# A change to a kernel

A Trainium2 kernel in Tile. Each change is traced through the code before it is run; then its result is given, and at the end why.

## The inputs

From the reference program:

~~~python
D_MODEL = 1024
BATCH = 1
SEQ = 256
DEPTH = 1
DEC_BATCH = 1
DEC_SEQ = 1024
PAST_LEN = 128
N_GROUPS = 4
D_POOL = D_MODEL
D_CONV = D_MODEL
D_FNET = D_MODEL
G_POOL = D_POOL // N_GROUPS
G_FNET = D_FNET // N_GROUPS
POOL_WINDOWS = (2, 4, 8, 16)
CONV_WIDTH = 31
CONV_PAD = CONV_WIDTH // 2
D_FF = 4 * D_MODEL
D_PLE = 256
N_BRANCH = 3
D_IN = D_POOL + 2 * D_CONV + D_FNET + N_BRANCH * D_MODEL
SPLITS = (D_POOL, D_POOL + 2 * D_CONV, D_POOL + 2 * D_CONV + D_FNET)
EPS = 1e-6
kernel_name = "hybrid_pool_conv_fourier_encoder"
_first_inputs = setup_inputs
_narrow_inputs = setup_inputs
~~~

The reference program's inputs, by name, type and shape:

~~~text
x_prompt: float32 [1, 256, 1024]
x_sample: float32 [1, 1024, 1024]
p_prompt: float32 [1, 1, 256, 256]
p_sample: float32 [1, 1, 1024, 256]
norm_mix_g: float32 [1, 1024]
w_in: float32 [1, 1024, 7168]
b_gate: float32 [1, 3072]
pool_w: float32 [1, 4, 256, 256]
pool_scale: float32 [1, 1024]
conv_w: float32 [1, 31, 1024]
conv_b: float32 [1, 1024]
conv_ln_g: float32 [1, 1024]
conv_ln_b: float32 [1, 1024]
conv_out_w: float32 [1, 1024, 1024]
fnet_w: float32 [1, 4, 256, 256]
w_o: float32 [1, 1024, 1024]
norm_ff_g: float32 [1, 1024]
w_ff1: float32 [1, 1024, 4096]
w_ff2: float32 [1, 4096, 1024]
norm_ple_g: float32 [1, 1024]
w_ple_gate: float32 [1, 1024, 1024]
w_ple_proj: float32 [1, 256, 1024]
final_norm_g: float32 [1024]
~~~

## The kernel

This version passes the check below. Parts that the changes do not touch are left out, as marked.

~~~python
from collections import deque
import numpy as np
import concourse.bass as bass
import concourse.tile as tile
from concourse import mybir
F32 = mybir.dt.float32
F32R = mybir.dt.float32r
AF = mybir.ActivationFunctionType
ALU = mybir.AluOpType
P = 128
KT = 8
S = 1024
R = 256
T = S + R
SLOT = 1288
WIDE = 1328
GAP = 15
TAPS = 31
# ... lines 19 to 24 stand in the diff
V_GMIX, V_GFF, V_GPLE, V_GFIN, V_BG, V_PS, V_CB, V_LG, V_LB, V_CWT = 0, 8, 16, 24, 32, 56, 64, 72, 80, 88
NV = V_CWT + KT * TAPS
NEDGE = 4 * 40
NCONST = NV + P + 10 + 1 + 4 + NEDGE
class Weights:
    def __init__(self, nc, pool, units):
        self.nc, self.pool, self.units = nc, pool, units
        self.raw, self.split = {}, {}
        self.loaded = self.prepared = self.at = 0
    def load(self, upto, parts=1):
        todo = []
        while self.loaded < min(upto, len(self.units)):
            i = self.loaded
            if self.units[i][1] is not None:
                self.raw[i] = self.pool.tile([P, 1024], F32, tag="wr", bufs=2, name=f"wr{i}")
                for c in range(0, 1024, 1024 // parts):
                    cols = slice(c, c + 1024 // parts)
                    todo.append(lambda t=self.raw[i][:, cols], src=self.units[i][1][:, cols]:
                                self.nc.sync.dma_start(out=t, in_=src))
# ... lines 44 to 53 left out
    def prepare_parts(self, parts):
        raw = self.raw.pop(self.prepared)
        hi, lo = self.operands()
        for c in range(0, 1024, 1024 // parts):
            cols = slice(c, c + 1024 // parts)
# ... lines 59 to 62 left out
    def operands(self):
        i = self.prepared
        self.prepared += 1
        self.split[i] = tuple(self.pool.tile([P, 1024], F32R, tag=t, bufs=3, name=f"{t}{i}") for t in ("wh", "wl"))
        return self.split[i]
    def prepare(self, upto):
        nc = self.nc
        while self.prepared < min(upto, len(self.units)):
            i = self.prepared
            self.load(i + 1)
            raw = self.raw.pop(i)
            eng = self.units[i][0]
            hi, lo = self.operands()
            if eng in "dq":
                nc.vector.tensor_copy(out=hi, in_=raw)
            else:
                nc.scalar.activation(out=hi, in_=raw, func=AF.Copy)
            (nc.gpsimd if eng in "pq" else nc.vector).tensor_tensor(
                out=lo, in0=raw, in1=hi[:, :].bitcast(F32), op=ALU.subtract)
    def next(self, ahead=2, loads=3):
        i = self.at
        self.at += 1
        self.prepare(i + 1 + ahead)
        self.load(i + loads + ahead)
        return self.split.pop(i)
def trunk_tile(tc, nc, a):
    from contextlib import ExitStack
# ... lines 90 to 101 stand in the diff
    count = [0]
    def slot(tag, dt=F32, name="x"):
        count[0] += 1
        cols = WIDE if tag in "vc" else SLOT
        return bp.tile([P, cols], dt, tag=tag, bufs=BUFS[tag], name=f"{name}{count[0]}")
# ... lines 107 to 118 stand in the diff
    o = NV
    ident = cst[:, o:o + P]
    o += P
    mhalf = cst[:, o:o + 10]
    o += 10
    ones_col = cst[:, o:o + 1]
    o += 1
# ... lines 126 to 130 left out
    def vec(base, i):
        return cst[:, base + i:base + i + 1]
    bg = deque()
    def pump(budget):
        while bg and budget > 0:
            try:
                budget -= next(bg[0])
            except StopIteration:
# ... lines 139 to 150 stand in the diff
    TB = tuple((b, b, n) for b, n in NB)
    def mtile(ps, w, xs, wcs, blocks=TB, xo=0, first=True, last=True):
        for j, (x, wc) in enumerate(zip(xs, wcs)):
            passes(ps, w, x, wc, xo, blocks, first and j == 0, last and j == len(xs) - 1)
    def split(src, tag, name, cols=T, lo_tag=None, eng=dve):
        hi = slot(tag, dt=F32R, name=name + "h")
        lo = slot(lo_tag or tag, dt=F32R, name=name + "l")
# ... lines 158 to 163 stand in the diff
        for _ in token_sums(pc, ss, lo, hi):
            pass
        return rsqrt_of(pc, n)
    def token_sums(pc, ss, lo=0, hi=T):
        for j in range((hi - lo) // P):
            pe.matmul(pc[:, j:j + 1], ss[:, lo + j * P:lo + (j + 1) * P], ones_col, start=True, stop=True)
            yield
    def rsqrt_of(pc, n):
        count[0] += 1
        c = cp.tile([P, 10], F32, tag="cmp", bufs=2, name=f"cmp{count[0]}")
        r = cp.tile([P, 10], F32, tag="cmr", bufs=2, name=f"cmr{count[0]}")
        dve.tensor_scalar(out=c[:, :n], in0=pc[:, :n], scalar1=1.0 / 1024.0, scalar2=EPS,
                          op0=ALU.mult, op1=ALU.add)
        pool.tensor_tensor(out=r[:, :n], in0=c[:, :n], in1=mhalf[:, :n], op=ALU.pow)
        return r
    def token_rows(r, dst, lo=0, hi=T, by_dma=True):
        n = (hi - lo) // P
        if by_dma:
            ps = sm_psum()
            pe.matmul(ps[:n, :P], r[:, :n], ident, start=True, stop=True)
            count[0] += 1
            rt = cp.tile([10, P], F32, tag="cmt", bufs=1, name=f"cmt{count[0]}")
            act.activation(out=rt[:n, :], in_=ps[:n, :P], func=AF.Copy)
            d = dp.tile([1, T], F32, tag=f"rt{count[0]}", name=f"d_rt{count[0]}")
            sp.dma_start(out=d[:, lo:hi].rearrange("o (j p) -> (o j) p", p=P), in_=rt[:n, :])
            sp.dma_start(out=dst[:, lo:hi], in_=d[:, lo:hi].to_broadcast([P, hi - lo]))
            return
        for j0 in range(0, n, 4):
            ps = sm_psum()
            m = min(4, n - j0)
            for j in range(m):
                pe.matmul(ps[:, j * P:(j + 1) * P], r[:, j0 + j:j0 + j + 1].to_broadcast([P, P]), ident,
                          start=True, stop=True)
            act.activation(out=dst[:, lo + j0 * P:lo + (j0 + m) * P], in_=ps[:, :m * P], func=AF.Copy)
    def token_stat(ss, dst, by_dma=True):
        token_rows(token_rsqrt(ss), dst, by_dma=by_dma)
    def stat_steps(ss, dst, k0, k1):
        r = []
        return {k0: lambda: r.append(token_rsqrt(ss)), k1: lambda: token_rows(r[0], dst)}
    w_in = a["w_in"]
    folded = [spill(1024, "wf") for _ in range(8)]
    pool_in = [spill(2048, "wp") for _ in range(3)]
    w_fold = a["w_fold"]
    units = [("d", a["w_proj"][0]), ("d", a["w_proj"][1]), ("d", a["w_fnet"][0]), ("d", w_fold[0]), ("d", w_fold[1])]
    units += [("d", a["w_fnet"][1])] + [("p", w_fold[i]) for i in range(2, 6)] + [("q", w_fold[6]), ("q", w_fold[7])] + [(None, None)] * 2
    units += [("p", pool_in[g][:, n * 1024:(n + 1) * 1024]) for g in (2, 1, 0) for n in (1, 0)]
    units += [("a", w_in[24]), ("a", w_in[25])]
    units += [("a", folded[g]) for g in range(4)]
    units += [("a", a["w_sp"])]
    units += [("a", folded[4 + g]) for g in range(4)]
    for i in range(8):
        units += [("a", w_in[8 + i]), ("a", w_in[i])]
        if i < 7:
# ... lines 217 to 231 stand in the diff
        sp.dma_start(out=t[:, :1024], in_=a["w_pool"][b])
        return t
    PARTS = (slice(0, 512), slice(512, T)), (slice(0, T),)
    pt = []
    halves = W.load(1, 2)
    halves[0]()
    for k in range(2):
        t = slot("q", name="pT")
        for cols in PARTS[k]:
            sp.dma_start(out=t[:, cols], in_=a["pT"][k][:, cols])
        pt.append(t)
        if k == 0:
            halves[1]()
    W.load(2)
    F = []
    for k in range(KT):
        t = slot("F", name="xT")
        sp.dma_start(out=t[:, :T], in_=a["xT"][k])
        F.append(t)
    sp.dma_start(out=cst, in_=a["cst"])
    wpr = pool_raw(0, "s")
    W.load(4)
    rb = row_tile("rb")
    proj_d = spill(8 * T, "proj")
    ph, mw_t, mw_d, X = [], [], [], []
    ss = slot("c", name="ss")
    def square(k):
        if k == 0:
            act.activation(out=ss[:, :T], in_=F[k][:, :T], func=AF.Square)
        else:
            sq = slot("v", name="sq")
# ... lines 263 to 267 left out
    def proj(ps, w, i, k, between=None):
# ... lines 269 to 275 left out
        sp.dma_start(out=proj_d[:, i * T:(i + 1) * T], in_=prj.pop(i)[:, :T])
# ... lines 277 to 291 left out
        for src, h, l, n in ((pm_[:, :512], t[:, :512], t[:, 512:1024], 512),
                             (ps_[:4], mid[0][:4, g * 256:(g + 1) * 256], mid[1][:4, g * 256:(g + 1) * 256], 256)):
# ... lines 294 to 305 left out
    def fold_step(g, h, eng=act):
        w, m = W.next(0, 1), wp[g // 2]
        ps = mm_psum()
# ... lines 309 to 314 left out
        src = ps[:, :1024].rearrange("p (k n j) -> p n k j", n=2, k=4)
        cols = slice(h * 512, (h + 1) * 512)
# ... lines 317 to 332 left out
        sp.dma_start(out=pool_in[g].rearrange("p (n x) -> p n x", n=2)[:, :, cols],
                     in_=st[:, :1024].rearrange("p (n x) -> p n x", n=2))
# ... lines 335 to 338 left out
        hi = slot("R", dt=F32R, name="xnh")
        xnh.append(hi)
        return act.activation(out=hi[:, :T], in_=F[k][:, :T], func=AF.Copy)
    def xn_lo(k, eng=dve):
        lo = slot("R", dt=F32R, name="xnl")
# ... lines 344 to 346 left out
    E = mybir.EngineType
    with tc.manual_schedule(engines={E.PE, E.DVE, E.Activation, E.Pool}):
        steps = W.prepare_parts(2)
# ... lines 350 to 356 left out
        for _ in steps:
# ... lines 358 to 360 left out
        wp = [pool_slots(), None]
        W.prepare(2)
        w = W.next(0, 1)
        pss = [mm_psum(), mm_psum()]
        for k, blocks, inner in ((0, TB[:1], 1), (0, TB[1:], 1), (1, TB, 0)):
            (wh, wl), (xh, xl) = w, ph[k]
            order = [(j, n) for j in range(3) for n in range(2)]
            if not inner:
                order.sort(key=lambda jn: jn[1])
            for j, n in order:
                ww, xx = ((wh, xh), (wl, xh), (wh, xl))[j]
                wc = k * 512 + n * P
# ... lines 373 to 393 left out
        ps = proj_tile(4)
# ... lines 395 to 401 left out
        wp[1] = pool_slots()
# ... lines 403 to 406 left out
        ps = mm_psum()
# ... lines 408 to 410 left out
        ps = mm_psum()
# ... lines 412 to 472 left out
        last = xn_hi(7), xn_lo(7)
# ... lines 474 to 507 left out
    def pooled(i, u):
        win = 1 + i // 2
        e = edge[:, (win - 1) * 40:win * 40]
        s, lo, hi = u, 0, 1304
        bufs = [slot("c", name="w1"), slot("c", name="w2")]
# ... lines 513 to 523 left out
        for c0, c1, e0 in ((8, 16, 0), (1024, 1048, 8), (1288, 1296, 32)):
            dve.tensor_tensor(out=s[:, c0:c1], in0=s[:, c0:c1], in1=e[:, e0:e0 + c1 - c0], op=ALU.mult)
        r = bufs[win % 2]
        for c0, n, o0 in ((8, S, 0), (1040, R, S)):
# ... lines 528 to 532 left out
    def pair(xs, blocks=TB, between=()):
        between = dict(between)
        ws = [W.next(), W.next(1)]
        pss = [mm_psum(), mm_psum()]
        for k in range(len(xs) + 2):
            for n in range(2):
                j = k - 2 * n
                if 0 <= j < len(xs):
                    ins = passes(pss[n], ws[n], xs[j], K8[j], 0, blocks, j == 0, j == len(xs) - 1)
            if k in between:
                with tc.issue_after(ins.ins):
                    between[k]()
        return pss
    inside = {}
    def single():
        w = W.next()
        ps = mm_psum()
        for j in range(KT):
            ins = passes(ps, w, X[j], K8[j], 0, TB, j == 0, j == KT - 1)
            if j in inside:
                with tc.issue_after(ins.ins):
                    inside.pop(j)()
        return ps
    def up_evac(i, ps):
        u = slot("v", name="up")
        for c0, c1 in ((0, 8), (1032, 1040), (1296, 1304)):
# ... lines 559 to 564 left out
        ps = single()
# ... lines 566 to 570 left out
    Z = []
# ... lines 572 to 586 left out
    for i, ps in enumerate(pss_u):
# ... lines 588 to 592 left out
        ps = single()
# ... lines 594 to 611 left out
        for po, xo, n in blocks:
# ... lines 613 to 625 left out
        ps = mm_psum()
        mtile(ps, w, Z, K8, EB)
        u_evac(("e", g), ps, EB, EW)
    wh, wl = W.next()
    dve.tensor_copy(out=wh.rearrange("p (k j) -> p k j", k=KT)[:, :, 4:8],
                    in_=f32(wl.rearrange("p (k j) -> p k j", k=KT)[:, :, 0:4]))
    ps = mm_psum()
# ... lines 633 to 640 left out
        ps = mm_psum()
        mtile(ps, w, Z, K8, OB, xo=EW)
# ... lines 643 to 688 left out
    SW, waiting, free = [], deque(), []
    def swish_splits():
        while free and waiting:
            SW.append(split(C[waiting.popleft()], "R", "sw"))
            yield 1.4
    def layernorm():
# ... lines 695 to 703 left out
        ss = slot("v", name="lss")
        for i in range(8):
# ... lines 706 to 710 left out
            else:
                sq = slot("c", name="lsq")
# ... lines 713 to 715 left out
        rb = row_tile("rb")
# ... lines 717 to 719 left out
        for i in range(8):
# ... lines 721 to 728 left out
            waiting.append(i)
            yield from swish_splits()
    for i in range(8):
        pg = single()
# ... lines 733 to 737 left out
        for c0, c1 in ((0, 8), (520, 527), (655, HV), (HV, HV + 7), (HV + 519, HV + 527), (HV + 655, 2 * HV)):
# ... lines 739 to 755 left out
    def reload(d, tag="s", name="rl", cols=T, dt=F32):
        t = slot(tag, dt=dt, name=name)
        (pool if dt == F32R else sp).dma_start(out=t[:, :cols], in_=d)
        return t
    X = SW
    M = [None] * 8
# ... lines 762 to 795 left out
        for j, pair in enumerate(PAIRS):
# ... lines 797 to 814 left out
    def last_tokens(g, loc, ps):
# ... lines 816 to 826 left out
        last = loc["last"] = cp.tile([P, 8], F32, tag="last", bufs=2, name=f"last{count[0]}")
# ... lines 828 to 837 left out
        eng.tensor_tensor(out=y[:, :T], in0=y[:, :T], in1=gt[:, :T], op=ALU.mult)
# ... lines 839 to 842 left out
    def position_dft(m, loc):
        g, ct = divmod(m, 2)
        gt = reload(gate_d[16 + m])
        ps = mm_psum()
# ... lines 847 to 872 left out
        add = [loc[g]["last"][:, 4 * ct + n:4 * ct + n + 1] for n in range(4)]
# ... lines 874 to 886 left out
    steps = [("conv", 0), ("conv", 1)] + [("pool", 0), ("pool", 1)]
# ... lines 888 to 893 left out
    loc = [{} for _ in range(4)]
    ahead = deque(step_load(*s) for s in steps[:2])
    for n, (kind, m) in enumerate(steps):
        if n + 2 < len(steps):
            ahead.append(step_load(*steps[n + 2]))
        now = ahead.popleft()
        if kind == "pool":
            pool_out(m, *now)
            continue
# ... lines 903 to 907 left out
        if m == 7:
            first = channel_dft(0, loc[0])
            inside.update({0: lambda: (usp_load(), dft_load(0, "R")),
                           1: lambda: dft_load(1, "R"),
                           2: lambda: (dft_load(2, "R"), dft_load(3, "R"))})
            inside.update({k: lambda: next(first) for k in range(4, KT)})
        if m == 0:
            pss = pair(X)
# ... lines 916 to 922 stand in the diff
            pass
        dve.tensor_tensor(out=now[:, :T], in0=ps[:, :T], in1=now[:, :T], op=ALU.mult)
        gated.append((7, now))
        for g in range(3):
            if g < 2:
                m_load(g + 2)
            pos = [position_dft(2 * g + ct, loc) for ct in range(2)]
            chan = channel_dft(g + 1, loc[g + 1])
            for c in "0000C00C1C011C+1C111":
                if c == "+":
                    gate_mult(pool)
                    gate_add()
                else:
                    next(chan if c == "C" else pos[int(c)])
# ... lines 937 to 943 stand in the diff
                gate_add()
# ... lines 945 to 1064 stand in the diff
                             in_=proj_d.rearrange("p (k t) -> p k t", t=T)[:, 4 * h:4 * h + 4, S:T])
    with tc.manual_schedule(engines={E.PE, E.DVE, E.Activation, E.Pool}):
# ... lines 1067 to 1073 stand in the diff
            return t[:, (n % 4) * R:(n % 4 + 1) * R]
        def gate_a(n):
            t = quarter(tk, n)
            dve.tensor_tensor(out=t, in0=pss[n][:, :R], in1=rb2[:, S:T], op=ALU.mult)
            act.activation(out=t, in_=t, func=AF.Sigmoid)
        def gate_b(n):
            i = order[n]
            t = quarter(tk, n)
            h = H[i][:, S:T]
            dve.tensor_tensor(out=t, in0=t, in1=quarter(pj2[i // 4], i), op=ALU.mult)
            dve.tensor_tensor(out=h, in0=h, in1=t, op=ALU.add)
        def gate_c(n, eng, between=lambda: None):
            i = order[n]
            h = H[i][:, S:T]
            sq = wk[:, (1 + n % 4) * R:(2 + n % 4) * R] if n else fs2
            act.activation(out=sq, in_=h, func=AF.Square)
            between()
            if n:
                eng.tensor_tensor(out=fs2, in0=fs2, in1=sq, op=ALU.add)
            act.activation(out=quarter(hy[i // 4], i), in_=h, func=AF.Copy, scale=vec(V_GFIN, i))
        def out_first(i, eng):
            y = H[i][:, :S]
            if eng is dve:
                dve.scalar_tensor_tensor(out=y, in0=y, scalar=vec(V_GFIN, i), in1=rb[:, :S],
                                         op0=ALU.mult, op1=ALU.mult)
            else:
                eng.tensor_tensor(out=y, in0=y, in1=rb[:, :S], op=ALU.mult)
            sp.dma_start(out=a["yT"][i][:, :S], in_=y)
        by_dve = {4: (0, 1), 5: (2,), 6: (3,)}
        by_pool = {4: (4,), 7: (5,)}
        base = W.at
        for n, i in enumerate(order):
            w = kept[i] if i in kept else W.next(0, 1)
            if n == 3:
                r = token_rsqrt(fs, 0, S)
                W.prepare(base + 3)
            if n == 4:
# ... lines 1111 to 1117 stand in the diff
                gate_c(m, pool)
            for k in by_dve.get(n, ()):
                out_first(k, dve)
            if n < 2:
                next(steps)
            if n == 7:
                gate_b(6)
# ... lines 1125 to 1128 left out
            if n == 1:
                next(steps, None)
            if n == 0:
                W.load_into([slot("s", name="wr") for _ in range(2)])
            for k in by_pool.get(n, ()):
                out_first(k, pool)
            if n != 2:
                W.prepare(base + n + 1)
            if 0 < n < 3:
                k = 3 + n
                act.activation(out=H[k][:, :S], in_=H[k][:, :S], func=AF.Copy, scale=vec(V_GFIN, k))
# ... lines 1140 to 1144 left out
        token_rows(r, rb, S, T, by_dma=False)
# ... lines 1146 to 1182 left out
    hi = _round12(t)
# ... lines 1184 to 1189 left out
def _edge_table():
# ... lines 1191 to 1202 left out
    return out.reshape(1, 160)
def _layout(i):
    f = np.float32
    def unit(w, m):
        return w.reshape(KT, P, m, P).transpose(2, 1, 0, 3).reshape(m, P, KT * P)
    out = {}
    out["xT"] = np.ascontiguousarray(np.concatenate([i["x_sample"][0], i["x_prompt"][0]], 0).T).reshape(KT, P, T)
    out["pT"] = np.ascontiguousarray(np.concatenate([i["p_sample"][0, 0], i["p_prompt"][0, 0]], 0).T).reshape(2, P, T)
    w = i["w_in"][0]
    wf = w[:, 3 * 1024:4 * 1024]
    cols = []
    mid = np.zeros((1024, P), f)
    for g in range(4):
        b = wf[:, g * 256:(g + 1) * 256]
        fold = np.zeros((1024, P), f)
        fold[:, 1:] = b[:, :128:-1]
        mid[:, g] = b[:, 128]
        cols += [b[:, :128], fold]
    out["w_in"] = unit(np.concatenate([w[:, 1024:3 * 1024]] + cols + [w[:, 4 * 1024:]], 1), 48)
    out["w_fold"] = w[:, :1024].reshape(2, 512, 4, 2, P).transpose(2, 0, 4, 3, 1).reshape(8, P, 1024)
    out["w_sp"] = unit(mid, 1)[0]
    out["w_conv"] = unit(i["conv_out_w"][0], 8)
# ... lines 1225 to 1231 stand in the diff
    def cols_of(v, n):
        return v.reshape(n, P).T
    cst = [cols_of(i[n], m) for n, m in (
        ("norm_mix_g", 8), ("norm_ff_g", 8), ("norm_ple_g", 8), ("final_norm_g", 8), ("b_gate", 24),
        ("pool_scale", 8), ("conv_b", 8), ("conv_ln_g", 8), ("conv_ln_b", 8))]
    cst.append(i["conv_w"][0].reshape(TAPS, KT, P).transpose(2, 1, 0).reshape(P, KT * TAPS))
    cst += [np.eye(P, dtype=f), np.full((P, 10), -0.5, f), np.ones((P, 1), f),
# ... lines 1239 to 1242 left out
    return {k: np.ascontiguousarray(v, dtype=f) for k, v in out.items()}
def kernel(**inputs):
    import concourse.bacc as bacc
    from concourse.bass_utils import run_bass_kernel_spmd
    arrays = _layout({k: np.asarray(v) for k, v in inputs.items()})
    nc = bacc.Bacc("TRN2", target_bir_lowering=False, num_devices=1)
    aps = {k: nc.dram_tensor(f"in_{k}", v.shape, F32, kind="ExternalInput").ap() for k, v in arrays.items()}
    aps["yT"] = nc.dram_tensor("out_yT", (KT, P, T), F32, kind="ExternalOutput").ap()
    with tile.TileContext(nc) as tc:
        trunk_tile(tc, nc, aps)
    res = run_bass_kernel_spmd(nc, [{f"in_{k}": v for k, v in arrays.items()}], core_ids=[0])
    y = res.results[0]["out_yT"].reshape(1024, T)
    return (np.ascontiguousarray(y[:, S:].T).reshape(1, R, 1024), np.ascontiguousarray(y[:, :S].T).reshape(1, S, 1024))
~~~

## The check

Each version is built for the chip and then run in the instruction-level simulator with its race detector on. The run must end, and the outputs must be finite and agree with the reference within bounds. A version can fail by a data race, a semaphore race, a deadlock, NaN or inf, wrong values, a read of memory that it has not written, or a refusal by the build. The simulator fills memory that was never written with NaN and refuses most reads of bytes that still belong to an earlier tile. Tile gives a tile its slot at its first write; tiles of one tag take their slots in the order in which the code first writes them, while other ready work may be reordered; a deadlock over slots is found when the kernel is built.

## Change 1, to the kernel above

~~~diff
--- before.py
+++ after.py
@@ -19,6 +19,8 @@
 HT = (TAPS + 1) // 2
 HV = 664
 HC = 648
+NH = T // 2
+HB = ((0, 0, 320), (512, 320, 320))
 NB = ((0, 512), (512, 512), (1024, 256))
 EW, OW = 642, 638
 EPS = 1e-6
@@ -90,12 +92,20 @@
     with ExitStack() as ctx:
         _trunk(ctx, tc, nc, a)
 def _trunk(ctx, tc, nc, a):
+    from contextlib import ExitStack
     cp = ctx.enter_context(tc.tile_pool(name="const", bufs=1))
     wp = ctx.enter_context(tc.tile_pool(name="wts", bufs=2))
     bp = ctx.enter_context(tc.tile_pool(name="big", bufs=1))
     dp = ctx.enter_context(tc.tile_pool(name="spill", bufs=1, space=bass.MemoryType.DRAM))
-    pm = ctx.enter_context(tc.tile_pool(name="pm", bufs=2, space=bass.MemoryType.PSUM))
-    pq = ctx.enter_context(tc.tile_pool(name="pq", bufs=2, space=bass.MemoryType.PSUM))
+    psum = {}
+    def psum_pools(stack, n, **pools):
+        psum.clear()
+        for name, (banks, bufs) in pools.items():
+            pool_ = stack.enter_context(tc.tile_pool(name=f"{name}{n}", bufs=bufs, space=bass.MemoryType.PSUM,
+                                                     reuse_waits="tile"))
+            psum[name] = pool_, banks
+    stage_psum = ExitStack()
+    psum_pools(stage_psum, 0, mm=(3, 2), sm=(1, 2))
     ctx.enter_context(tc.manual_schedule(engines={mybir.EngineType.SP}))
     dve, act, pe, pool, sp = nc.vector, nc.scalar, nc.tensor, nc.gpsimd, nc.sync
     BUFS = dict(R=16, F=8, v=2, c=2, q=2, s=3)
@@ -107,12 +117,14 @@
     def spill(cols, name):
         count[0] += 1
         return dp.tile([P, cols], F32, tag=f"{name}{count[0]}", name=f"d_{name}{count[0]}")
+    def psum_tile(tag):
+        count[0] += 1
+        pool_, banks = psum[tag]
+        return pool_.tile([P, 512 * banks], F32, tag=tag, name=f"{tag}{count[0]}")
     def mm_psum():
-        count[0] += 1
-        return pm.tile([P, 1536], F32, tag="mm", name=f"mm{count[0]}")
+        return psum_tile("mm")
     def sm_psum():
-        count[0] += 1
-        return pq.tile([P, 512], F32, tag="sm", name=f"sm{count[0]}")
+        return psum_tile("sm")
     def f32(ap):
         return ap.bitcast(F32)
     cst = cp.tile([P, NCONST], F32, name="cst")
@@ -139,12 +151,12 @@
                 bg.popleft()
     def drain():
         pump(1e9)
-    def passes(ps, w, x, wc, xo, blocks, first, last, between=None):
+    def passes(ps, w, x, wc, xo, blocks, first, last, between=None, resumed=False):
         (wh, wl), (xh, xl) = w, x
         for n, (ww, xx) in enumerate(((wh, xh), (wh, xl), (wl, xh))):
             for po, xb, size in blocks:
                 ins = pe.matmul(ps[:, po:po + size], ww[:, wc:wc + P], xx[:, xo + xb:xo + xb + size],
-                                start=first and n == 0, stop=last and n == 2)
+                                start=first and n == 0, stop=last and n == 2, skip_group_check=resumed)
                 if between:
                     next(between, None)
         return ins
@@ -158,6 +170,16 @@
         act.activation(out=hi[:, :cols], in_=src[:, :cols], func=AF.Copy)
         eng.tensor_tensor(out=lo[:, :cols], in0=src[:, :cols], in1=f32(hi[:, :cols]), op=ALU.subtract)
         return hi, lo
+    def half_operand(src, tag, name, eng=dve):
+        t = slot(tag, dt=F32R, name=name)
+        hi, lo = t[:, :NH], t[:, NH:2 * NH]
+        act.activation(out=hi, in_=src, func=AF.Copy)
+        eng.tensor_tensor(out=lo, in0=src, in1=f32(hi), op=ALU.subtract)
+        return hi, lo
+    def by_blocks(x):
+        return x.rearrange("p (b c) -> p b c", c=NH // 2)
+    def half_of(ps):
+        return ps[:, :1024].rearrange("p (b c) -> p b c", c=512)[:, :, :NH // 2]
     def token_rsqrt(ss, lo=0, hi=T):
         n = (hi - lo) // P
         pc = sm_psum()
@@ -217,15 +239,12 @@
             units += [("a", w_in[26 + 2 * i]), ("a", w_in[27 + 2 * i])]
     units += [("a", w_in[40 + i]) for i in range(8)]
     units += [("d", a["w_conv"][i]) for i in range(8)]
-    units += [("d", a["w_o"][i]) for i in range(8)]
-    for j in range(8):
-        units += [("d", a["w_ff1"][4 * j + i]) for i in range(4)]
-        units += [("d", a["w_ff2"][4 * j + i]) for i in range(4)]
-    units += [("q", a["w_gate"][i]) for i in range(8)] + [("p", a["w_gate"][i]) for i in range(5)]
+    units += [("a", a["w_o"][i]) for _ in range(2) for i in range(8)]
     def row_tile(name):
         count[0] += 1
         return cp.tile([P, T], F32, tag="rb", bufs=1, name=f"{name}_{count[0]}")
-    W = Weights(nc, wp, units)
+    wpool = wp
+    W = Weights(nc, wpool, units)
     K8 = [k * P for k in range(KT)]
     def pool_raw(b, tag):
         t = slot(tag, name="wpr")
@@ -916,7 +935,9 @@
         ps = pss[m] if m < 2 else single()
         if m < 7:
             conv_out(m, ps, now)
-    X = []
+    MG = [[None] * KT, [None] * KT]
+    def merged_split(k, half, eng=dve):
+        MG[half][k] = half_operand(M[k][:, half * NH:half * NH + NH], "R", "mg", eng)
     bs = row_tile("bs")
     with tc.manual_schedule(engines={E.PE, E.DVE, E.Activation, E.Pool}):
         for _ in first:
@@ -937,7 +958,9 @@
             for _ in chan:
                 pass
             if g == 2:
-                X += [split(M[k], "R", "mg", eng=(dve, pool)[k]) for k in range(2)]
+                for k in range(2):
+                    for half in range(2):
+                        merged_split(k, half, (dve, pool)[k])
             next(pos[1])
             gate_mult(pool)
             if g < 2:
@@ -945,120 +968,387 @@
         pos = [position_dft(6 + ct, loc) for ct in range(2)]
         for _ in range(6):
             next(pos[0])
-        X += [split(M[2], "R", "mg")]
+        merged_split(2, 0)
+        merged_split(2, 1)
         gate_add()
         next(pos[0])
         gate_mult(pool)
         for _ in range(6):
             next(pos[1])
-        X += [split(M[3], "R", "mg")]
+        merged_split(3, 0)
+        merged_split(3, 1)
         gate_add()
         next(pos[1])
         gate_mult(pool)
         for k in range(4, KT):
             if k > 5:
                 gate_add()
-            X.append(split(M[k], "R", "mg"))
+            merged_split(k, 0)
+        for k in range(4, KT):
+            merged_split(k, 1)
     H = [None] * 8
-    ss = None
-    def square_sum(i, ss, h, lo=0, hi=T, tag="v", sq_tag="q"):
-        if ss is None:
-            ss = slot(tag, name="hss")
-            act.activation(out=ss[:, lo:hi], in_=h[:, lo:hi], func=AF.Square)
-        else:
-            sq = slot(sq_tag, name="hsq")
-            act.activation(out=sq[:, lo:hi], in_=h[:, lo:hi], func=AF.Square)
-            dve.tensor_tensor(out=ss[:, lo:hi], in0=ss[:, lo:hi], in1=sq[:, lo:hi], op=ALU.add)
-        return ss
-    def scaled_split(h, g, name):
-        hi = slot("R", dt=F32R, name=name + "h")
-        lo = slot("R", dt=F32R, name=name + "l")
-        act.activation(out=hi[:, :T], in_=h[:, :T], func=AF.Copy, scale=g)
-        dve.scalar_tensor_tensor(out=lo[:, :T], in0=h[:, :T], scalar=g, in1=f32(hi[:, :T]),
-                                 op0=ALU.mult, op1=ALU.subtract)
-        return hi, lo
-    def h_evac(i, ps):
-        nonlocal ss
-        x = reload(a["xT"][i])
-        H[i] = slot("F", name="h")
-        dve.tensor_tensor(out=H[i][:, :T], in0=ps[:, :T], in1=x[:, :T], op=ALU.add)
-        ss = square_sum(i, ss, H[i])
-    for i, ps in enumerate(pair(X)):
-        h_evac(i, ps)
-    for i in range(2, 8):
-        h_evac(i, single())
-    X = [scaled_split(H[k], vec(V_GFF, k), "hn") for k in range(KT)]
+    HALF = (slice(0, NH), slice(NH, T))
+    h_d = [spill(T, "h") for _ in range(KT)]
+    def half_square(ss, h, half, first):
+        cols = HALF[half]
+        if first:
+            act.activation(out=ss[:, cols], in_=h[:, cols], func=AF.Square)
+            return
+        sq = slot("q", name="hsq")
+        act.activation(out=sq[:, :NH], in_=h[:, cols], func=AF.Square)
+        dve.tensor_tensor(out=ss[:, cols], in0=ss[:, cols], in1=sq[:, :NH], op=ALU.add)
+    def residual(i, half):
+        x = slot("s", name="x")
+        sp.dma_start(out=x[:, :NH], in_=a["xT"][i][:, HALF[half]])
+        return x
+    def h_evac(i, half, ps, x):
+        cols = HALF[half]
+        if half == 0:
+            H[i] = slot("F", name="h")
+        dve.tensor_tensor(out=by_blocks(H[i][:, cols]), in0=half_of(ps), in1=by_blocks(x[:, :NH]), op=ALU.add)
+        act.dma_start(out=h_d[i][:, cols], in_=H[i][:, cols])
+        half_square(ss, H[i], half, i == 0)
+    def normed(k, half):
+        cols = HALF[half]
+        dve.scalar_tensor_tensor(out=H[k][:, cols], in0=H[k][:, cols], scalar=vec(V_GFF, k), in1=rb[:, cols],
+                                 op0=ALU.mult, op1=ALU.mult)
+    OPS = {n: [None] * 4 for n in ("B11", "B21", "B22", "T1", "T2", "T3", "T4")}
+    ss = slot("c", name="hss")
+    with tc.manual_schedule(engines={E.PE}):
+        for half in range(2):
+            pss, ws, xs = [], [], []
+            for i in range(8):
+                xs.append(residual(i, half))
+                if i < 2:
+                    ws.append(W.next())
+                    pss.append(mm_psum())
+                    if i == 0:
+                        continue
+                    for k in range(10):
+                        for n in range(2):
+                            j = k - 2 * n
+                            if 0 <= j < KT:
+                                passes(pss[n], ws[n], MG[half][j], K8[j], 0, HB, j == 0, j == KT - 1)
+                    for n in range(2):
+                        h_evac(n, half, pss[n], xs[n])
+                else:
+                    w = W.next()
+                    ps = mm_psum()
+                    for j in range(KT):
+                        passes(ps, w, MG[half][j], K8[j], 0, HB, j == 0, j == KT - 1)
+                    h_evac(i, half, ps, xs[i])
+                if half and i == 1:
+                    rb = row_tile("rb")
+                    r = token_rsqrt(ss, 0, NH)
+                if half and i == 2:
+                    token_rows(r, rb, 0, NH)
+                if half and i >= 3:
+                    for k in {3: (0, 4), 4: (1, 5), 5: (2, 6), 6: (3, 7)}.get(i, ()):
+                        normed(k, 0)
+                        OPS["B21" if k > 3 else "B11"][k % 4] = half_operand(H[k][:, HALF[0]], "R", "xn")
+        stage_psum.close()
+        stage_psum = ExitStack()
+        psum_pools(stage_psum, 1, z=(2, 4))
+        z_psum = lambda: psum_tile("z")
+        t_d = {n: spill(16 * NH, n.lower()) for n in OPS}
+        ring = [0]
+        def weight_split(src):
+            ring[0] += 1
+            t = wpool.tile([P, 1024], F32R, tag=("wh", "wl")[ring[0] % 2], bufs=3, name=f"wx{ring[0]}")
+            hi, lo = t[:, :512], t[:, 512:]
+            act.activation(out=hi, in_=src, func=AF.Copy)
+            dve.tensor_tensor(out=lo, in0=src, in1=f32(hi), op=ALU.subtract)
+            return hi, lo
+        def pair_raw(i):
+            if i == 0:
+                r = [slot("v", name="wr") for _ in range(2)]
+            else:
+                count[0] += 1
+                r = [wpool.tile([P, 1024], F32, tag="wr", bufs=2, name=f"wr{count[0]}_{n}") for n in range(2)]
+            for n in range(2):
+                sp.dma_start(out=r[n][:, :1024], in_=a["w_ff1"][i + 16 * n])
+            return [r[n // 2][:, (n % 2) * 512:(n % 2 + 1) * 512] for n in range(4)]
+        def add(out, x, y, op=ALU.add):
+            dve.tensor_tensor(out=out, in0=x, in1=y, op=op)
+        def pair_weights(i):
+            a11, a12, a21, a22 = pair_raw(i)
+            w = {}
+            def make(n):
+                if n == "P1":
+                    w[n] = weight_split(a11)
+                elif n == "P2":
+                    w[n] = weight_split(a12)
+                elif n == "P5":
+                    add(a21, a21, a22)
+                    w[n] = weight_split(a21)
+                    add(a11, a21, a11, ALU.subtract)
+                    add(a21, a22, a11, ALU.subtract)
+                elif n == "P6":
+                    w[n] = weight_split(a11)
+                elif n == "P7":
+                    w[n] = weight_split(a21)
+                elif n == "P3":
+                    add(a12, a12, a11, ALU.subtract)
+                    w[n] = weight_split(a12)
+                else:
+                    w[n] = weight_split(a22)
+                return w[n]
+            return make
+        SECOND = {"P1": "B11", "P2": "B21", "P3": "B22", "P4": "T4", "P5": "T1", "P6": "T2", "P7": "T3"}
+        OPEN = ("P1", "P2", "P5")
+        sequence = [(int(s[1]), "P" + s[0]) for s in "10 20 11 21 50 60 51 70 61 30 71 40 31 41".split()]
+        sequence += [(i, n) for i in range(2, 16) for n in ("P1", "P5", "P6", "P2", "P7", "P3", "P4")]
+        makers, made = {}, deque()
+        prepared = 0
+        def prepare(upto):
+            nonlocal prepared
+            while prepared < min(upto, len(sequence)):
+                i, n = sequence[prepared]
+                if i not in makers:
+                    makers[i] = pair_weights(i)
+                made.append(makers[i](n))
+                prepared += 1
+        Z, S_, out_x, out_y = {}, {}, {}, {}
+        def square_relu(out, x):
+            dve.scalar_tensor_tensor(out=out, in0=x, scalar=0.0, in1=x, op0=ALU.max, op1=ALU.mult)
+        def keep(n, i, x):
+            sp.dma_start(out=t_d[n][:, i * NH:(i + 1) * NH], in_=x)
+        def evacuate(i, n):
+            z = Z[i, "P5" if n in ("P5", "P3") else "P2" if n == "P2" else "P1"]
+            if n == "P1":
+                out_x[i] = slot("s", name="hx")
+                act.activation(out=by_blocks(out_x[i][:, :NH]), in_=half_of(z), func=AF.Copy)
+            elif n == "P2":
+                x = out_x[i][:, :NH]
+                add(by_blocks(x), half_of(z), by_blocks(x))
+                square_relu(x, x)
+                keep("B11", i, x)
+            elif n == "P5":
+                out_y[i] = slot("q" if i % 2 else "s", name="hy")
+                act.activation(out=by_blocks(out_y[i][:, :NH]), in_=half_of(z), func=AF.Copy)
+            elif n == "P6":
+                act.activation(out=by_blocks(out_x[i][:, NH:T]), in_=half_of(z), func=AF.Copy)
+            elif n == "P7":
+                y = out_y[i][:, :NH]
+                add(by_blocks(y), half_of(z), by_blocks(y))
+                square_relu(y, y)
+                keep("B22", i, y)
+            elif n == "P3":
+                x = out_x[i][:, NH:T]
+                add(by_blocks(x), half_of(z), by_blocks(x))
+                square_relu(x, x)
+            else:
+                b11, b12, b22, b21 = (t[:, c] for t in (out_x[i], out_y[i]) for c in HALF)
+                act.activation(out=by_blocks(b21), in_=half_of(z), func=AF.Relu)
+                act.activation(out=b21, in_=b21, func=AF.Square)
+                t = slot("F", name="ht")
+                t1, t2 = t[:, :NH], t[:, NH:T]
+                add(t1, b12, b11, ALU.subtract)
+                keep("T1", i, t1)
+                add(b12, b22, b12, ALU.subtract)
+                keep("T3", i, b12)
+                add(t2, b22, t1, ALU.subtract)
+                keep("T2", i, t2)
+                keep("B21", i, b21)
+                add(b11, b21, t2, ALU.subtract)
+                keep("T4", i, b11)
+        def product(i, n, w, between=()):
+            if n in OPEN:
+                Z[i, n] = z_psum()
+            z = Z[i, "P5" if n in ("P5", "P3") else "P2" if n == "P2" else "P1"]
+            for k in range(4):
+                passes(z, w, OPS[SECOND[n]][k], k * P, 0, HB, n in OPEN and k == 0, k == 3, resumed=n not in OPEN)
+                if k in between:
+                    between[k]()
+            evacuate(i, n)
+        def second_sums():
+            nonlocal stat_ps, r
+            stat_ps = z_psum()
+            for _ in token_sums(stat_ps, ss, NH, T):
+                pass
+            r = rsqrt_of(stat_ps, 5)
+        def second_rows():
+            for j in range(5):
+                c = 512 + j * P if j < 4 else P
+                pe.matmul(stat_ps[:, c:c + P], r[:, j:j + 1].to_broadcast([P, P]), ident, start=True, stop=True)
+            act.activation(out=rb[:, NH:NH + 512], in_=stat_ps[:, 512:1024], func=AF.Copy)
+            act.activation(out=rb[:, NH + 512:T], in_=stat_ps[:, P:2 * P], func=AF.Copy)
+            q = [(H[k][:, :NH], H[k][:, NH:T], H[k + 4][:, :NH], H[k + 4][:, NH:T]) for k in range(4)]
+            for k in range(4):
+                normed(k, 1)
+                b11, b12, b21, b22 = q[k]
+                add(b11, b12, b11, ALU.subtract)
+                OPS["T1"][k] = half_operand(b11, "R", "xn")
+            for k in range(4):
+                normed(k + 4, 1)
+                b11, b12, b21, b22 = q[k]
+                add(b11, b22, b11, ALU.subtract)
+                OPS["T2"][k] = half_operand(b11, "R", "xn")
+            for k in range(4):
+                b11, b12, b21, b22 = q[k]
+                add(b12, b22, b12, ALU.subtract)
+                OPS["T3"][k] = half_operand(b12, "v" if k < 2 else "c", "xn")
+                add(b21, b21, b11, ALU.subtract)
+            for k in range(4):
+                OPS["B22"][k] = half_operand(q[k][3], "F", "xn")
+            for k in range(4):
+                OPS["T4"][k] = half_operand(q[k][2], "F" if k else "q", "xn")
+        stat_ps = None
+        AHEAD = 5
+        for at, (i, n) in enumerate(sequence):
+            prepare(at + 1 + AHEAD)
+            hooks = {0: {3: second_sums}, 1: {2: second_rows}}.get(at, {})
+            product(i, n, made.popleft(), hooks)
+        SUMS = (("P1", "B11", 0, 0), ("P6", "T2", 0, 1), ("P7", "T3", 1, 1), ("P4", "T4", 1, 0),
+                ("P2", "B21", 0, 0), ("P5", "T1", 1, 1), ("P3", "B22", 0, 1))
+        S2, S3 = {}, {}
+        steps2 = [(p, tp) for p in range(7) for tp in range(8)]
+        def block(i, j, tp, t=None):
+            if t is None:
+                count[0] += 1
+                t = wpool.tile([P, 1024], F32, tag="wr", bufs=2, name=f"wr{count[0]}")
+            sp.dma_start(out=t, in_=a["w_ff2"][(i * 2 + j) * 8 + tp])
+            return t
+        raws2, ops2 = deque(), deque()
+        def load2(n):
+            p, tp = steps2[n]
+            name, second = SUMS[p][:2]
+            raw = {}
+            raw["t"] = slot("s", name="tr")
+            sp.dma_start(out=raw["t"][:, :T], in_=t_d[second][:, tp * T:(tp + 1) * T])
+            if name == "P1":
+                raw["a"] = block(0, 0, tp)
+                S3[tp] = block(1, 0, tp, slot("R", name="s3")[:, :1024])
+            elif name != "P7":
+                raw["a"] = block(*{"P6": (1, 1), "P4": (1, 1), "P2": (0, 1), "P5": (0, 0), "P3": (0, 1)}[name], tp)
+            raws2.append(raw)
+        def prepare2(n):
+            p, tp = steps2[n]
+            name = SUMS[p][0]
+            raw = raws2.popleft()
+            x = [half_operand(raw["t"][:, c], "vc"[n % 2], "tx") for c in HALF]
+            w = raw.get("a")
+            if name == "P1":
+                add(S3[tp], w, S3[tp], ALU.subtract)
+            elif name == "P6":
+                t = S2[tp] = slot("R", name="s2")[:, :1024]
+                add(t, w, S3[tp], ALU.subtract)
+                w = t
+            elif name == "P7":
+                w = S3.pop(tp)
+            elif name == "P5":
+                add(w, S2[tp], w)
+            elif name == "P3":
+                add(w, w, S2.pop(tp), ALU.subtract)
+            count[0] += 1
+            hi, lo = (wpool.tile([P, 1024], F32R, tag=t, bufs=3, name=f"{t}f{count[0]}") for t in ("wh", "wl"))
+            act.activation(out=hi, in_=w, func=AF.Copy)
+            dve.tensor_tensor(out=lo, in0=w, in1=f32(hi), op=ALU.subtract)
+            ops2.append((x, (hi, lo)))
+        loaded2 = prepared2 = 0
+        ss = row_tile("hss")
+        XP = [[None] * KT, [None] * KT]
+        def scaled_half(k, half):
+            t = slot("R", dt=F32R, name="hp")
+            hi, lo = t[:, :NH], t[:, NH:T]
+            h, g = H[k][:, HALF[half]], vec(V_GPLE, k)
+            act.activation(out=hi, in_=h, func=AF.Copy, scale=g)
+            dve.scalar_tensor_tensor(out=lo, in0=h, scalar=g, in1=f32(hi), op0=ALU.mult, op1=ALU.subtract)
+            XP[half][k] = hi, lo
+        for n, (p, tp) in enumerate(steps2):
+            name, _, oh, th = SUMS[p]
+            while loaded2 < min(n + 3, len(steps2)):
+                load2(loaded2)
+                loaded2 += 1
+            while prepared2 < min(n + 2, len(steps2)):
+                prepare2(prepared2)
+                prepared2 += 1
+            if p == 0 and 1 < tp < 6:
+                for k in (2 * tp - 4, 2 * tp - 3):
+                    H[k] = slot("F", name="h")
+                    sp.dma_start(out=H[k][:, :T], in_=h_d[k])
+            x, w = ops2.popleft()
+            if tp == 0 and name in OPEN:
+                Z = [z_psum() for _ in range(4)]
+            for m in range(4):
+                for t in range(2):
+                    passes(Z[m], w, x[t], t * 512 + m * P, 0, HB, tp == 0 and t == 0 and name in OPEN,
+                           tp == 7 and t == 1, resumed=name not in OPEN)
+                if tp == 7:
+                    h = by_blocks(H[4 * oh + m][:, HALF[th]])
+                    add(h, half_of(Z[m]), h)
+                    if name in ("P2", "P5", "P3"):
+                        half_square(ss, H[4 * oh + m], th, m == 0 and name != "P3")
+            if p == 4 and tp == 7:
+                for k in range(4, KT):
+                    half_square(ss, H[k], 0, False)
+            if p == 5 and tp < 4:
+                scaled_half(tp, 0)
+                scaled_half(4 + tp, 0)
+            if p == 6 and tp < 4:
+                scaled_half(4 + tp, 1)
+        for k in range(4):
+            scaled_half(k, 1)
+        stage_psum.close()
+    psum_pools(ctx, 2, mm=(3, 2), sm=(1, 2))
+    units = [("q", a["w_gate"][i]) for i in (0, 1, 2, 3, 4, 5, 6, 7, 0, 1)]
+    W = Weights(nc, wpool, units + [("p", a["w_gate"][i]) for i in range(2, 7)])
+    rb2 = slot("v", name="rb2")
+    kept = {}
+    fs = slot("q", name="fs")
+    def gate_product(ps, w, blocks):
+        for k in range(KT):
+            for n, (wn, xn) in enumerate(((0, 0), (0, 1), (1, 0))):
+                for po, half, xo, size in blocks:
+                    pe.matmul(ps[:, po:po + size], w[wn][:, K8[k]:K8[k] + P], XP[half][k][xn][:, xo:xo + size],
+                              start=k == 0 and n == 0, stop=k == KT - 1 and n == 2)
+    def first_gate(i, ps, pj, blocks, lo, hi):
+        t = slot("s", name="pg")
+        for po, half, xo, m in blocks:
+            c = half * NH + xo
+            dve.tensor_tensor(out=t[:, c:c + m], in0=ps[:, po:po + m], in1=rb2[:, c:c + m], op=ALU.mult)
+        act.activation(out=t[:, lo:hi], in_=t[:, lo:hi], func=AF.Sigmoid)
+        yield
+        dve.tensor_tensor(out=t[:, lo:hi], in0=t[:, lo:hi], in1=pj[:, lo:hi], op=ALU.mult)
+        dve.tensor_tensor(out=H[i][:, lo:hi], in0=H[i][:, lo:hi], in1=t[:, lo:hi], op=ALU.add)
+        yield
+        fresh = [c for c in ((lo, min(hi, NH)), (max(lo, NH), hi)) if c[0] < c[1] and started.isdisjoint({c[1]})]
+        for c0, c1 in fresh:
+            started.add(c1)
+            act.activation(out=fs[:, c0:c1], in_=H[i][:, c0:c1], func=AF.Square)
+        rest = [c for c in ((lo, min(hi, NH)), (max(lo, NH), hi)) if c[0] < c[1] and c not in fresh]
+        if not rest:
+            yield
+            return
+        lo, hi = rest[0][0], rest[-1][1]
+        sq = slot("q", name="hsq")
+        act.activation(out=sq[:, lo:hi], in_=H[i][:, lo:hi], func=AF.Square)
+        yield
+        dve.tensor_tensor(out=fs[:, lo:hi], in0=fs[:, lo:hi], in1=sq[:, lo:hi], op=ALU.add)
     rb = row_tile("rb")
-    stat = stat_steps(ss, rb, 2, 4)
-    ss = None
-    XP = []
-    for j in range(8):
-        hid = []
-        pss = pair(X, between=stat) if j == 0 else []
-        for i in range(4):
-            if j == 0 and i < 2:
-                ps = pss[i]
-            else:
-                ps = single()
-            t = slot("s", name="ff")
-            dve.scalar_tensor_tensor(out=t[:, :T], in0=ps[:, :T], scalar=0.0, in1=rb, op0=ALU.max, op1=ALU.mult)
-            act.activation(out=t[:, :T], in_=t[:, :T], func=AF.Square)
-            hi = slot(("v", "v", "c", "c")[i], dt=F32R, name="hh")
-            lo = slot(("q", "q", "s", "s")[i], dt=F32R, name="hl")
-            act.activation(out=hi[:, :T], in_=t[:, :T], func=AF.Copy)
-            dve.tensor_tensor(out=lo[:, :T], in0=t[:, :T], in1=f32(hi[:, :T]), op=ALU.subtract)
-            hid.append((hi, lo))
-        for q in range(4):
-            w = W.next()
-            pss2 = [mm_psum(), mm_psum()]
-            for ks in ((0, 1), (2, 3)) if q == 0 else ((0, 1, 2, 3),):
-                for n in range(2):
-                    mtile(pss2[n], w, [hid[k] for k in ks], [k * 256 + n * P for k in ks],
-                          first=ks[0] == 0, last=ks[-1] == 3)
-            for n in range(2):
-                h = H[2 * q + n]
-                dve.tensor_tensor(out=h[:, :T], in0=h[:, :T], in1=pss2[n][:, :T], op=ALU.add)
-                if j == 7:
-                    XP.append(scaled_split(h, vec(V_GPLE, 2 * q + n), "hp"))
-                    ss = square_sum(2 * q + n, ss, h, tag="s", sq_tag="R" if q < 3 else "q")
-    rb2 = slot("v", name="rb2")
-    stat = stat_steps(ss, rb2, 2, 4)
-    kept = {}
-    fs = None
-    def first_gate(i, ps, pj):
-        nonlocal fs
-        t = slot("s", name="pg")
-        for po, xo, m in TB[:2]:
-            dve.tensor_tensor(out=t[:, xo:xo + m], in0=ps[:, po:po + m], in1=rb2[:, xo:xo + m], op=ALU.mult)
-        act.activation(out=t[:, :S], in_=t[:, :S], func=AF.Sigmoid)
-        yield
-        dve.tensor_tensor(out=t[:, :S], in0=t[:, :S], in1=pj[:, :S], op=ALU.mult)
-        dve.tensor_tensor(out=H[i][:, :S], in0=H[i][:, :S], in1=t[:, :S], op=ALU.add)
-        yield
-        sq = slot("q", name="hsq")
-        act.activation(out=sq[:, :S], in_=H[i][:, :S], func=AF.Square)
-        yield
-        if fs is None:
-            fs = sq
-        else:
-            dve.tensor_tensor(out=fs[:, :S], in0=fs[:, :S], in1=sq[:, :S], op=ALU.add)
-    pss = pair(XP, TB[:2], stat)
-    for i in range(8):
+    started = set()
+    A_, B_ = ((0, 0, 0, 320), (512, 0, 320, 320)), ((1024, 1, 0, S - NH),)
+    turns = [(i, A_, 0, NH) for i in range(2)] + [(i, A_ + B_, 0, S) for i in range(2, 8)]
+    turns += [(i, B_, NH, S) for i in range(2)]
+    halves = []
+    for n, (i, blocks, lo, hi) in enumerate(turns):
         pj = slot("s", name="pj")
-        act.dma_start(out=pj[:, :S], in_=proj_d[:, i * T:i * T + S])
-        if i < 2:
-            ps = pss[i]
-        else:
-            w = W.next() if i < 7 else W.next(0, 4)
-            if i > 4:
-                kept[i] = w
-            ps = mm_psum()
-            mtile(ps, w, XP, K8, TB[:2])
-        steps = first_gate(i, ps, pj)
-        if i < 7:
+        act.dma_start(out=pj[:, lo:hi], in_=proj_d[:, i * T + lo:i * T + hi])
+        last = n == len(turns) - 1
+        w = W.next(0, 4) if last else W.next()
+        if n > 6:
+            kept[i] = w
+        ps = mm_psum()
+        gate_product(ps, w, blocks)
+        if n == 0:
+            token_rows(token_rsqrt(ss, 0, NH), rb2, 0, NH)
+        if n == 1:
+            token_rows(token_rsqrt(ss, NH, T), rb2, NH, T)
+        steps = first_gate(i, ps, pj, blocks, lo, hi)
+        if not last:
             for _ in steps:
                 pass
-        if i == 3:
+        if n == 3:
             pj2 = [slot("c", name="pj") for _ in range(2)]
             for h in range(2):
                 sp.dma_start(out=pj2[h][:, :4 * R].rearrange("p (k t) -> p k t", t=R),
@@ -1067,7 +1357,7 @@
         next(steps)
         wk = slot("v", name="wk")
         tk = slot("s", name="tk")
-        order = (7, 6, 5, 0, 1, 2, 3, 4)
+        order = (1, 0, 7, 2, 3, 4, 5, 6)
         fs2 = wk[:, :R]
         pss = {}
         def quarter(t, n):
@@ -1111,7 +1401,7 @@
                 hy = [slot("q", name="hy") for _ in range(2)]
                 token_rows(r, rb, 0, S, by_dma=False)
             pss[n] = mm_psum()
-            mtile(pss[n], w, XP, K8, ((0, S, R),))
+            gate_product(pss[n], w, ((0, 1, S - NH, R),))
             if n > 1:
                 gate_b(n - 2)
             for m in {4: (0, 1)}.get(n, (n - 3,) if n > 4 else ()):
@@ -1225,7 +1515,7 @@
     out["w_o"] = unit(i["w_o"][0], 8)
     out["w_ff1"] = unit(i["w_ff1"][0], 32)
     out["w_gate"] = unit(i["w_ple_gate"][0], 8)
-    out["w_ff2"] = i["w_ff2"][0].reshape(8, 4, P, 4, 256).transpose(0, 3, 2, 1, 4).reshape(32, P, 1024)
+    out["w_ff2"] = i["w_ff2"][0].reshape(2, 8, 2, P, 2, 512).transpose(4, 0, 1, 3, 2, 5).reshape(32, P, 1024)
     out["w_proj"] = i["w_ple_proj"][0].reshape(2, P, 2, 512).transpose(2, 1, 0, 3).reshape(2, P, 1024)
     for name, src in (("w_pool", i["pool_w"][0]), ("w_fnet", i["fnet_w"][0])):
         out[name] = src.reshape(2, 2, 2, P, 256).transpose(0, 3, 1, 2, 4).reshape(2, P, 1024)
~~~

### Trace

1. Hunks in order.
 - Constants: `NH` = 640; `HB` puts two 320-column blocks in two PSUM banks.
 - PSUM pools become staged: `mm`(3 banks, 2 bufs) + `sm`(1, 2), then `z`(2, 4), then `mm`+`sm` again.
 - `passes` gains `resumed`; `half_operand`, `by_blocks` and `half_of` are new.
 - Units: `w_o` is listed twice; the ff and gate units leave the first `Weights`.
 - The merge splits per half into tag `R`.
 - The `w_o`, ff1, ff2 and gate stages are rewritten (tags R, F, v, c, q, s, wr, wh, wl, z).
 - The tail changes `order` and its product; `w_ff2` gets a new layout.

2. PSUM totals. `mm=(3, 2), sm=(1, 2)` is 6+2 = 8 banks; `z=(2, 4)` is 8. Each stage closes before the next opens. How `reuse_waits="tile"` acts inside the builder is not printed; nothing shown contradicts it.

3. Merge. Each `merged_split` fills one R tile of 1280 columns (SLOT is 1288). Eight k by two halves is 16 tiles, R=16. The old code used hi and lo tiles per k, also 16. M is only read, and all its reads precede the H tiles.

4. `w_o` loop. Two plain `W.next()` calls in the opening pair prepare units 0..3 with three wh/wl slots. Can that hang? Unit 3's split waits for product 0, and SP's load of raw 5 waits for raw 3's split. Product 0 needs MG, units 0 and 1 and a free mm tile, none behind that SP load; residuals 0 and 1 are issued earlier. Only PE and SP are held in order, so it resolves. At i=7 of each half a single product is live.

5. Statistics. `half_square(ss, H[i], half, i == 0)` initialises each half before it is accumulated. The first half's sum is complete before `token_rsqrt(ss, 0, NH)` at half 1, i=1. `normed(k, 0)` overwrites H after `act.dma_start(out=h_d[i][:, cols], ...)` was traced from those bytes, so the DMA holds a tracked read. `B11` and `B21` take 8 R slots freed by `MG[0]`; `T1` and `T2` take 8 freed by `MG[1]`.

6. Does `second_rows` deadlock on v? Both v slots hold `pair_raw(0)`. T3[0] and T3[1] need them, and product 7 (`70`) needs T3. The raws free at the splits of positions 9 (`30`) and 11 (`40`). The weight ring has 3+3 slots, so position 9 reuses position 3's slot and 11 reuses 5's. Product 5 (`60`) needs only T2, in R. Hence product 5, split 11, T3, product 7: no cycle. T3[2] and T3[3] take the c slots, one of them after `hss` is read by `second_sums`.

7. F tag. H fills 8. After the T3 loop H[0..3] have no readers, so `B22` takes four slots. T4[0] goes to q, freeing H[4]; T4[1] takes that slot, T4[2] takes H[5]'s, T4[3] takes H[6]'s. H[7]'s slot serves `ht`. Total 4+3+1 = 8. q holds T4[0] plus one odd `hy`. s holds hx0, hx1 and hy0; hx2 comes at position 14, after i=0 ended at 11.

8. SP order at `pair_raw(2)`: it is issued at at=9, waiting for the i=1 splits at 12 and 13. Position 13 reuses position 7's slot, so it needs product 7, which needs T3 but no later SP transfer. Closed.

9. z tiles. First writes: P1_0, stat, P2_0, P1_1, P2_1. The fifth needs one free: stat ends in `second_rows` at product 1. Then P5_0 and P5_1 reuse the P2 tiles and stat's place; long-lived are P1_0, P1_1, P5_0, P5_1, exactly four. Allocation comes from a pool of free slots, not forced rotation. The stat rows write columns 512..1023 and 128..255, after `r` took columns 0..4.

10. Resumed groups. The Trainium skill's PSUM page says that a matmul without `first_mm` adds where the bits are set, and that vector and scalar accesses leave the bits alone. P1's start sets both 320-column ranges; P6, P7 and P4 pass `n in OPEN and k == 0` as false. No other group opens in those banks meanwhile, so they add.

11. ff1 algebra. S1=a21+a22, S2=S1-a11, then a22-S2=a11-a21=S3, and a12-S2=S4. T1=b12-b11, T2=b22-T1, T3=b22-b12, T4=b21-T2, the sign that makes addition right. Evacuation: P1+P2=C11; U2=P1+P6; U3=U2+P7; C22=U3+P5; C12=U2+P5+P3; C21=U3+P4. `square_relu` gives max(x,0)·x. The old form squared max(x,0)·rb; `normed` now applies rb beforehand, which is equivalent. In-place updates such as `add(a11, a21, a11, ...)` follow P1's split in both sequences.

12. Spill indexing. `t_d[n][:, i*NH:(i+1)*NH]` for i=2tp and 2tp+1 is read as `tp*T:(tp+1)*T`, 1280 columns, x[0] and x[1]. The layout `reshape(2,8,2,P,2,512).transpose(4,0,1,3,2,5)` gives row (out half*2+hidden half)*8+tp and columns t*512+out, matching `block` and `t * 512 + m * P`. Last: (3*8+7)=31.

13. ff2 algebra. S3=A11-A21; S2=A22-S3; P5 uses A11+S2=S1; P3 uses A12-S2. H updates: P1 to (0,0), U2 to (0,1), U3 to (1,1), U3+P4 to (1,0), P2 to (0,0), P5 to (1,1), P5+P3 to (0,1). All four quadrants are complete. The base is `h_d`, the unnormalised h, loaded at tp=2..5 as H[0..7], before the first use at tp=7.

14. ff2 slots. R: S3 8, S2 8; S3 is gone after p=2, XP half 0 takes 8 at p=5, and the rest follows S2's pops at p=6. Each step's x takes both v or both c slots alternately. wr: the load at n+2 needs n's raw released, and it was prepared earlier. Trip n=0 loads three: the third SP load waits for `prepare2(0)`, whose data precede it.

15. ff2 statistics. `ss` (row tile) starts half 0 at P2 m=0, adds H[4..7] afterwards; half 1 starts at P5 m=0, P3 adds H[0..3]. `scaled_half` at p=5 reads finished half 0, and at p=6 finished H[4..7] half 1. The single `rb` buffer was last read at at=1, so `hss` may take it.

16. Gate stage. Turns: i=0,1 A; 2..7 A+B; 0,1 B: every i covers 0..1023. B reads XP half 1 at 0..383; the tail reads 384..639. `fs` is fresh at 640 on n=0 and 1024 on n=2; later turns add. Unit indices 0..9 match the turns. `kept` holds units 7, 8, 9 for i=7, 0, 1; `order` starts 1, 0, 7, so unit 10 waits for i=7 at the third place, as the ring needs. Remaining units 2..6 match `order[3:]`. `W.next(0, 4)` loads through 12, leaving two of 15 for `load_into`. `steps` still yields three times, and `fs` ends before n==3.

17. Names. The second `Weights` repeats names such as `wh0` and `wr0`. Whether the builder objects is not shown; no fault can be rested on it.

18. Weighing. No printed line yields a missing writer, a wrong sign or a slot cycle. The riskiest access is T3 in the v slots still held by `pair_raw(0)`, closed by the ring reusing position 5's slot for split 11 while product 5 needs only T2. The residual risk is the z allocation and builder details. The forecast is a pass.

Verdict before the run: it passes the check (chance of passing: 79 in 100).

### Result

The version passed the check. It also gave the right result on a Trainium2 chip.

## Why change 1 passed

A near version read memory that it had not written, or went out of bounds:

~~~text
RuntimeError: Attempt to read data for sbuf tensor hss_748_12443 (id: 897) accessed memory that's potentially conflicting with
  - rb_575_8324 (line 245, 
~~~

From that version to this one:

~~~diff
--- before.py
+++ after.py
@@ -1279,5 +1279,5 @@
                     add(h, half_of(Z[m]), h)
                     if name in ("P2", "P5", "P3"):
-                        half_square(ss, H[4 * oh + m], th, (name, m) == ("P5", 0))
+                        half_square(ss, H[4 * oh + m], th, m == 0 and name != "P3")
             if p == 4 and tp == 7:
                 for k in range(4, KT):
~~~

The statistic tile is where it breaks most easily. `ss = row_tile("hss")` takes the single buffer of tag `rb`, so its columns begin as an earlier tile's bytes. Under `SUMS`, half 0 is first summed at `P2` (p = 4, `th` = 0). Half 1 is first summed at `P5` (p = 5, `th` = 1), and `P3` only adds to it. Each half therefore needs one `first` call, in which `half_square` writes `ss[:, cols]` by `AF.Square` and reads nothing of `ss`. `m == 0 and name != "P3"` gives exactly those two: `P2` with `m` 0, and `P5` with `m` 0.

The near version had `(name, m) == ("P5", 0)`. Its `P2` call at `m` 0 fell through to `in0=ss[:, cols]`, a read of columns 0 to 639 that no instruction had written under the name `hss`. The message names a read of `hss_748_12443` that conflicts with `rb_575_8324`, which fits the shared one-buffer tag. It names no instruction, but the `P2` call at `m` 0 is the only call whose flag the two versions give differently, and its add is the first read of `ss`.

The rule is in the check's text and shows in the message: most reads of bytes that still belong to an earlier tile are refused. The later `half_square(ss, H[k], 0, False)` calls, for k = 4 to 7, come after that first write. The final `P4` update of those rows at p = 3 precedes them too.

The trace in hindsight. The forecast was right. Step 15 decided it: it gives both halves their first writer, half 0 at `P2` and half 1 at `P5`, the exact place where the near version broke. Step 18 ranked T3 in the v slots as the riskiest access and did not name the statistic tile.

Step 16 is false in "unit 10 waits for i=7 at the third place": the plain `W.next()` of turn n = 8 already calls `prepare(11)`, which prepares unit 10 and makes `W.prepare(base + n + 1)` at n = 0 of the tail do nothing. With the free pool of step 9, unit 10 takes the slot of unit 9, freed by i=1, first in `order`.

Steps 2 and 17 left builder behaviour open, for `reuse_waits="tile"` and the repeated names; the pass settles both for this kernel. The slot-cycle doubts of steps 4, 6, 8 and 9 are settled as well.

To carry over. When an accumulator shares a one-buffer tag and is filled in column halves by reordered products, find for each half the first call in execution order and check that its first-write condition is true there and false on every later call to that half.
